# A change to a kernel

A Trainium2 kernel in raw Bass. Each change is traced through the code before it is run; then its result is given, and at the end why.

## The inputs

From the reference program:

~~~python
D_MODEL = 1024
BATCH = 1
SEQ = 1024
DEPTH = 1
CONV_CH = D_MODEL // 2
CONV_WIDTH = 31
DA_HEADS = 4
DA_HEAD_DIM = 64
DA_V_DIM = 2 * DA_HEAD_DIM
ATTN_W = DA_HEADS * DA_V_DIM
N_BRANCH = 2
COL_CONV = 2 * CONV_CH
COL_Q = DA_HEADS * 2 * DA_HEAD_DIM
COL_K = DA_HEADS * 2 * DA_HEAD_DIM
COL_V = ATTN_W
COL_GATE = N_BRANCH * D_MODEL
IN_COLS = COL_CONV + COL_Q + COL_K + COL_V + COL_GATE
N_GROUPS = 4
EXPERTS_PER_GROUP = 8
N_EXPERTS = N_GROUPS * EXPERTS_PER_GROUP
TOP_K_IN_GROUP = 2
D_EXPERT = D_MODEL // 2
Q_BLOCK = 128
ROW_BLOCK = 128
EPS = 1e-6
HEAD_DIM = 64
RWKV_HEADS = 4
RWKV_N = 64
RWKV_W = RWKV_HEADS * RWKV_N
RWKV_DECAY_RANK = 64
RWKV_AAA_RANK = 64
RWKV_GATE_RANK = 128
RWKV_LN_EPS = 64e-5
MLSTM_HEADS = 4
MLSTM_DV = 64
MLSTM_DK = 32
MLSTM_W = MLSTM_HEADS * MLSTM_DV
MLSTM_CONV = 4
MLSTM_CHUNK = 64
GATE_SOFTCAP = 15.0
SWA_Q_HEADS = 4
SWA_KV_HEADS = 2
SWA_WINDOW = 128
SWA_W = SWA_Q_HEADS * HEAD_DIM
SWA_KV_W = SWA_KV_HEADS * HEAD_DIM
FOX_HEADS = 4
def setup_inputs(seed=0):
    out = dict(first_inputs(seed))
    for name, value in second_inputs(seed + 1).items():
        if name != "x":
            out[name + "_2"] = value
    return out
def setup_inputs(seed=0):
    import zlib
    import numpy as np
    out = dict(_drawn_inputs(seed))
    spreads = {}
    factors = {'lambda_q1': 3.038,
     'b_router_group': 3.118,
     'b_router_expert': 3.335,
     'rwkv_w_up_2': 4.029,
     'rwkv_ln_b_2': 6.377,
     'mlstm_conv_b_2': 4.361,
     'mlstm_b_i_2': 8.0,
     'swa_sinks_2': 42.885,
     'ffn_conv_b_2': 5.223}
    for name, (base, spread) in spreads.items():
        noise = np.random.default_rng([zlib.crc32(name.encode()), seed]).standard_normal(out[name].shape)
        drawn = base * np.exp(spread * noise) if base else spread * noise
        out[name] = jnp.asarray(drawn.astype(out[name].dtype))
    for name, factor in factors.items():
        out[name] = (out[name] * factor).astype(out[name].dtype)
    return out
~~~

## The kernel

This version passes the check below. Parts that the changes do not touch are left out, as marked.

~~~python
import math
from contextlib import ExitStack
import numpy as np
import concourse.bass as bass
from concourse import mybir
F32 = mybir.dt.float32
F32R = mybir.dt.float32r
I32 = mybir.dt.int32
U32 = mybir.dt.uint32
ACT = mybir.ActivationFunctionType
ALU = mybir.AluOpType
AX = mybir.AxisListType.X
P = 128
S = 1024
D = 1024
NT = S // P
# ... lines 17 to 22 left out
HEADS, HD, VD = 4, 64, 128
LAM_INIT = 0.8 - 0.6 * math.exp(0.0)
GROUPS, EPG = 4, 8
EXPERTS = GROUPS * EPG
DE = 512
FT = DE // P
# ... lines 29 to 31 left out
RW = 256
CHUNK = 32
ML0, SW0, FX0, N_IN = 1024, 1800, 2312, 3084
WINDOW = 128
DFF = 2816
FFT = DFF // P
def shape_constants():
    p, j = np.arange(P)[:, None], np.arange(P)[None, :]
    same = (p // CHUNK) == (j // CHUNK)
# ... lines 41 to 61 left out
    inside = (dist >= 0) & (dist < WINDOW)
# ... lines 63 to 87 left out
def vector_places():
    places, tile, row = {}, 0, 0
    for name, n in VECTORS:
        if row + n > P:
            tile, row = tile + 1, 0
# ... lines 93 to 95 left out
class Kernel:
# ... lines 97 to 110 left out
    def sem(self, name):
        self.sems.append(self.nc.alloc_semaphore(name))
        return self.sems[-1]
# ... lines 114 to 117 left out
    def sb(self, scope, name, shape, dt=F32, side=None):
        return scope.enter_context(self.nc.sbuf_tensor(name, shape, dt, side=side))
# ... lines 120 to 128 left out
    def vec(self, name, j=0, n=1):
        tile, row, _ = self.vplaces[name]
# ... lines 131 to 133 left out
class Opening:
    PAIRS = NT // 2
    def __init__(self, K, scope, x, x_dram, room):
        self.K, self.x, self.x_dram = K, x, x_dram
        self.tiles = vector_places()[1]
        self.rows = room[:, 0, 0:self.tiles * P].rearrange("p (t n) -> p t n", n=P)
# ... lines 140 to 149 left out
        for name, n in VECTORS:
            tile, row, _ = K.vplaces[name]
# ... lines 152 to 163 left out
    def on_sync_first(self, sp):
        table, source = self.K.tables["shape_consts"], self.K.A["shape_consts"]
        sp.dma_start(table[:, 0:P], source[:, 0:P]).then_inc(self.ident_landed, 16)
        sp.dma_start(self.gain_rows[:], rows_of(self.K.A["attn_norm_g"])).then_inc(self.gain_landed, 16)
# ... lines 168 to 173 left out
        for dst, src in self.sources:
# ... lines 175 to 191 left out
        K, nc = self.K, self.K.nc
# ... lines 193 to 206 left out
        K = self.K
        act.wait_ge(self.const_landed, 16)
        for dst, name in ((K.ident_r, "ident"), (K.causal_r, "causal"), (K.causal_t_r, "causal_t")):
# ... lines 210 to 213 left out
def norm_and_turn(K, tag, x, gain, hi, lo, room, landed=None, keep=None):
# ... lines 215 to 295 left out
        self.K, self.x, self.rstd, self.gain, self.hi, self.lo, self.xn = K, x, rstd, gain, hi, lo, xn
# ... lines 297 to 450 left out
        self.K, self.x, self.rstd, self.gain, self.hi, self.lo, self.xn = K, x, rstd, gain, hi, lo, xn
# ... lines 452 to 555 left out
def project_columns(K, tag, weight, h_hi, h_lo, units, slabs, norm, w, gates=None, stores=None, beside=None):
# ... lines 557 to 567 left out
    SLOTS = 4
    stored = [K.sem(f"{tag}_stored{b}") for b in range(SLOTS)] if stores else []
    with ExitStack() as scope, nc.Block() as block:
# ... lines 571 to 635 left out
        def _(act):
            act.sem_inc(kept, 4)
            done, sent, in_slot = [4], [0], [0] * SLOTS
            def fill(n):
                if n >= U + C:
                    return
                act.wait_ge(w_gained, n + 1)
                nc.scalar.activation(w_hi[:, n % 2], w[:, n % 2], ACT.Copy).then_inc(rounded, 1)
            def keep(dst, bank, func, scale, targets):
                if targets is None:
                    nc.scalar.activation(dst, bank, func, scale=scale).then_inc(kept, 1)
                    done[0] += 1
                    return
                slot = sent[0] % SLOTS
                if in_slot[slot]:
                    act.wait_ge(stored[slot], in_slot[slot])
# ... lines 652 to 656 left out
                for target, rows in targets:
                    act.dma_start(target, staged[rows]).then_inc(stored[slot], 16)
# ... lines 659 to 670 left out
            for u, (_, out, scale, func, wait) in enumerate(units):
                if u < 2:
                    continue
                if wait is not None:
# ... lines 675 to 698 left out
            for slot, count in enumerate(in_slot):
                if count:
                    act.wait_ge(stored[slot], count)
# ... lines 702 to 740 left out
def project_first(K, h_hi, h_lo, x, conv, qkv, gates, norm, opening):
    nc = K.nc
    PAD = TAPS - 1
    A_UNITS, SLABS, B_UNITS, SLOTS = 2 * CT, 3, 2 * KT, 4
# ... lines 745 to 771 left out
    with ExitStack() as scope, nc.Block() as block:
# ... lines 773 to 858 left out
        def _(act):
            opening.fetch_pair(act, 0)
            act.sem_inc(kept, 4)
# ... lines 862 to 864 left out
            def fill(n):
                if n >= CHUNKS_BEFORE + B_UNITS:
                    return
                loads[n % 2] += 16
                act.wait_ge(landed[n % 2], loads[n % 2])
                nc.scalar.activation(w_hi[:, n % 2, 0:size(n)], w[:, n % 2, 0:size(n)], ACT.Copy).then_inc(rounded, 1)
# ... lines 871 to 935 left out
            for slot in range(SLOTS):
                act.wait_ge(stored[slot], 16 * (2 * B_UNITS // SLOTS))
# ... lines 938 to 944 left out
        def _(dve):
# ... lines 946 to 966 left out
            dve.sem_inc(convolved, 1)
            def scale(t):
                place = qkv[:, t, 0:WIDTH].rearrange("p (g n) -> p g n", g=GROUPS_QK)
                tt(place, place, rstd[:, t, :].unsqueeze(2).to_broadcast([P, GROUPS_QK, HD]), ALU.mult).then_inc(q_scaled, 1)
# ... lines 971 to 986 left out
            ts(ss[:], ss[:], 1.0 / HD, EPS, ALU.mult, ALU.add).then_inc(q_meaned, 1)
# ... lines 988 to 1017 left out
def soft_attention(K, tag, q_tiles, k_tiles, values, v_col, dv, o, paired, exps_room, turned_room, decay=None, beside=None, heads=None):
# ... lines 1019 to 1030 left out
    k_made, q_made, k_split, q_split, filled, scored, peaked, exped, combined, turned, weighed, finished = (K.sem(f"{tag}_{n}") for n in
        ("k_made", "q_made", "k_split", "q_split", "filled", "scored", "peaked", "exped", "combined", "turned", "weighed", "finished"))
    shared = K.sem(f"{tag}_shared")
    decay_landed = [K.sem(f"{tag}_decay_landed{i}") for i in range(pairs)] if decay is not None else None
    with ExitStack() as scope, nc.Block() as block:
        q1 = K.sb(scope, f"{tag}_q1", [P, 4, S], F32R)
        k1 = K.sb(scope, f"{tag}_k1", [P, 4, S], F32R)
        k2 = K.sb(scope, f"{tag}_k2", [P, 4, S], F32R)
        q2 = q1 if decay is None else K.sb(scope, f"{tag}_q2", [P, 4, S], F32R)
# ... lines 1040 to 1043 left out
        def own(x):
            return slice(x * HD, (x + 1) * HD)
        def other(x):
            return own(1 - x)
# ... lines 1048 to 1055 left out
        def slot(i, x):
            return 2 * (i % 2) + x
        def last_score(i, x):
            return 2 * (NT * i + NT - 1) + x + 1
        if beside is not None:
# ... lines 1061 to 1063 left out
            @block.gpsimd
            def _(pool):
                for _ in range(beside.TURNS):
                    beside.turn(pool)
# ... lines 1068 to 1075 stand in the diff
                        pool.dma_start(k2[(1 - x) * HD:(1 - x) * HD + 2, slot(i, x), :], decay[2 * i + x]).then_inc(decay_landed[i], 16)
                if heads is not None:
                    for h in range(2):
                        heads.load_parts(pool, h)
        @block.tensor
        def _(pe):
            mm = nc.tensor.matmul
            def scores(u, x):
                i, t = units[u]
                if t == 0:
# ... lines 1086 to 1089 left out
                    if decay is not None:
# ... lines 1091 to 1095 left out
                for b in range(0, n, HALF):
                    keys = slice(b, min(b + HALF, n))
                    mm(bank[:, keys], q1[:, slot(i, x), queries], k1[:, slot(i, x), keys], start=True, stop=False)
                    mm(bank[:, keys], q2[:, slot(i, x), queries], k2[:, slot(i, x), keys], start=False, stop=(keys.stop < n))
# ... lines 1100 to 1114 left out
            def weigh(u):
# ... lines 1116 to 1132 left out
                last.then_inc(weighed, 1)
# ... lines 1134 to 1145 left out
        def _(act):
            def round_keys(i, x):
                if i >= 2:
                    act.wait_ge(scored, last_score(i - 2, x))
                for rows in (own(x), other(x)):
                    nc.scalar.activation(k1[rows, slot(i, x), :], k_tiles[own(x), i, :], ACT.Copy).then_inc(k_made, 1)
            def round_queries(i, x):
                nc.scalar.activation(q1[own(x), slot(i, x), :], q_tiles[own(x), i, :], ACT.Copy).then_inc(q_made, 1)
                if decay is not None:
                    nc.scalar.activation(q2[own(x), slot(i, x), :], q_tiles[own(x), i, :], ACT.Copy).then_inc(q_made, 1)
# ... lines 1156 to 1162 left out
            def keep_turned(u):
                for c, (of, x, j0, count, _) in enumerate(chunks):
# ... lines 1165 to 1167 left out
                    if u >= 2:
                        act.wait_ge(weighed, u - 1)
                    nc.scalar.activation(turned_room[u % 2][x][:, j0:j0 + count, :],
                                         K.ps[:, 4 + c % 2, 0:count * P].rearrange("p (j n) -> p j n", n=P), ACT.Copy).then_inc(kept[x], 1)
            def finish(u):
                i, t = units[u]
                act.wait_ge(shared, u + 1)
                act.wait_ge(weighed, u + 1)
# ... lines 1176 to 1194 left out
        def _(dve):
# ... lines 1196 to 1203 left out
            def keep_turned(u):
                for c, (of, x, j0, count, _) in enumerate(chunks):
# ... lines 1206 to 1208 left out
                    if u >= 2:
                        dve.wait_ge(weighed, u - 1)
# ... lines 1211 to 1226 left out
            def finish(u):
                i, t = units[u]
                dve.wait_ge(weighed, u + 1)
                place = o[:, i, t * P:(t + 1) * P]
# ... lines 1231 to 1245 stand in the diff
            for u, x in ((0, 0), (0, 1), (1, 0)):
                peaks(u, x)
            for u, (i, t) in enumerate(units):
                combine(u)
                if not paired and u >= 2:
                    finish(u - 2)
                if u + 1 < len(units):
# ... lines 1253 to 1258 stand in the diff
            if not paired:
                for u in (len(units) - 2, len(units) - 1):
                    finish(u)
            dve.drain()
def merge_branches(K, gates, conv, o, room, merged, first):
# ... lines 1264 to 1275 left out
    with ExitStack() as scope, nc.Block() as block:
# ... lines 1277 to 1285 left out
        def _(sp):
            for n in range(2 * C):
# ... lines 1288 to 1295 left out
                sp.dma_start(g[:, n % RING], gates[branch, c * P:(c + 1) * P]).then_inc(gate_landed[n % RING], 16)
# ... lines 1297 to 1330 left out
            def fill(n):
                act.wait_ge(landed[n % 2], 16 * (n // 2) + 16)
                nc.scalar.activation(w_hi[:, n % 2, :], w[:, n % 2, :], ACT.Copy).then_inc(rounded, 1)
# ... lines 1334 to 1409 left out
def project_and_route(K, srcT, weight, first, x, src, rows, logits, left, experts):
# ... lines 1411 to 1419 left out
    with ExitStack() as scope, nc.Block() as block:
# ... lines 1421 to 1508 left out
        def _(act):
# ... lines 1510 to 1525 left out
            for t in range(NT):
# ... lines 1527 to 1529 left out
                act.sem_inc(squared, 1)
# ... lines 1531 to 1579 left out
class ExpertWeights:
    SLOTS = 12
    def __init__(self, K):
        self.K = K
# ... lines 1584 to 1593 left out
    def load(self, sp, name, e, slots, free=None, split=None):
        weight = self.K.A[name][0][e:e + 1] if isinstance(e, int) else self.K.A[name][0][bass.ds(e, 1)]
        for j, slot in enumerate(slots):
            if split is not None:
                sp.wait_ge(split, free + j)
            if name == "w_down_e":
                dst, src = self.rooms[slot], weight.rearrange("e (p k) n -> p (e k) n", k=FT)[:, j, :]
            else:
                dst = self.rooms[slot].rearrange("p (k n) -> p k n", k=2)
                src = weight.rearrange("e (p k) n -> p (e k) n", k=KT)[:, 2 * j:2 * j + 2, :]
            sp.dma_start(dst, src).then_inc(self.landed[slot], 16)
# ... lines 1605 to 1618 left out
def choose_experts(K, logits, weights, dest, expert_of_block, pairs, index, experts, expert_rows):
# ... lines 1620 to 1623 left out
    with ExitStack() as scope, nc.Block(no_gpsimd_drain=True) as block:
        sb = lambda name, shape, dt=F32: K.sb(scope, f"c_{name}", shape, dt)
# ... lines 1626 to 1633 left out
        both = sb("both", [P, 2, NT, EXPERTS])
        gap, share = sb("gap", [P, NT]), sb("share", [P, NT])
        count_i, padded = sb("count_i", [P, EXPERTS], I32), sb("padded", [P, EXPERTS])
        ends, begins, ones = sb("ends", [P, EXPERTS]), sb("begins", [P, EXPERTS]), sb("ones", [P, EXPERTS])
# ... lines 1638 to 1760 left out
        def _(act):
            nc.scalar.activation(counters[:, 0], K.const("before"), ACT.Copy).then_inc(counting, 1)
            nc.scalar.activation(counters[:, 1], K.const("ones"), ACT.Copy).then_inc(counting, 1)
# ... lines 1764 to 1783 left out
def run_experts(K, rows, index, expert_of_block, pairs, results, experts, cleared, z_first):
    nc, A = K.nc, K.A
    SLOTS, PARTS, LEAD, GROUP = ExpertWeights.SLOTS, 8, 4, 4
# ... lines 1787 to 1793 left out
    with ExitStack() as scope, nc.Block() as block:
# ... lines 1795 to 1811 left out
        def _(pool):
            def gather(n, b):
                nc.gpsimd.tensor_copy(pick[:, b, :], index[:, bass.ds(n, 1)]).then_inc(picked, 1)
                pool.wait_ge(picked, n + 1)
                pool.sem_inc(fetching, 1)
# ... lines 1817 to 1831 left out
        def _(sp):
            used = sp.value_load(pairs[0:1, 0:1], min_val=1, max_val=BLOCKS // 2)
            sp.wait_ge(gathered[0], 16)
            def load(name, block, i, b, j):
                n, slot, _ = stream(i, b, j)
# ... lines 1837 to 1932 left out
        def _(act):
# ... lines 1934 to 1938 left out
            def round_step(i, b, j):
                n, slot, part = stream(i, b, j)
# ... lines 1941 to 2049 left out
def project_and_up(K, o_mlstm, gate_rows, yT, src, xn, first, out, rows):
# ... lines 2051 to 2067 left out
    at = {step: n for n, step in enumerate(order)}
# ... lines 2069 to 2077 left out
    with ExitStack() as scope, nc.Block() as block:
# ... lines 2079 to 2193 left out
        def _(pe):
# ... lines 2195 to 2210 left out
            def row(t):
# ... lines 2212 to 2383 left out
            def fill(n):
                if n >= len(order):
                    return
                j, m = order[n]
                if m in SUM_OF:
                    act.wait_ge(summed, 4 * j + SUM_OF[m] + 1)
                else:
                    act.wait_ge(u_landed[j % 2], 32 * (j // 2) + 32)
                if n >= RING:
                    act.wait_ge(made, n - RING + 1)
                elif n == 0:
                    act.wait_ge(w_split, LAST_W)
                else:
                    act.wait_ge(lows_done, 1)
                copy(ring(n)[0], left(j, m)).then_inc(rounded, 1)
# ... lines 2399 to 2552 left out
            def fill(n):
                if n >= len(order):
                    return
                dve.wait_ge(rounded, n + 1)
                hi, lo = ring(n)
                tt(lo, left(*order[n]), hi.bitcast(F32), ALU.subtract).then_inc(split, 1)
# ... lines 2559 to 2690 left out
        self.K, self.sums, self.k = K, sums, 0
# ... lines 2692 to 2722 left out
def ffn_down(K, f, head, rows, first, sums, y, src, out):
    nc, A = K.nc, K.A
    weight, gain_row = A["ffn_w_down_2"][0], A["norm_ffn_post_2"]
    DEPTH, SLOTS, H = FFT // 2, 4, NT // 2
# ... lines 2727 to 2736 left out
    with ExitStack() as scope, nc.Block() as block:
# ... lines 2738 to 2826 left out
        def _(act):
            def fill(n):
                i, k = steps[n]
                b = n % SLOTS
                if n >= SLOTS:
                    act.wait_ge(chunked, n - SLOTS + 1)
                if n >= 2:
                    act.wait_ge(landed[b], 16 * ((n - 2) // SLOTS + 1))
                nc.scalar.activation(w_hi[:, b, :], raw(n), ACT.Copy).then_inc(rounded, 1)
                if 2 <= n < FFT:
                    act.wait_ge(row_landed[n % SLOTS], 16 * ((n - 2) // SLOTS + 1))
                if 2 <= i <= 5:
                    act.wait_ge(formed, n - 2 * DEPTH + 1)
                nc.scalar.activation(s_hi[:, b, :], operand(i, k), ACT.Copy).then_inc(rounded, 1)
            def square(c, t, values):
                nc.scalar.activation(junk[:], values, ACT.Square, accum_out=ss[:, c, t:t + 1])
                act.drain()
                act.sem_inc(squared, 1)
# ... lines 2845 to 2872 left out
        def _(dve):
            tt, stt = nc.vector.tensor_tensor, nc.vector.scalar_tensor_tensor
            def form(n):
# ... lines 2876 to 2879 left out
                out, one, other, op = {5: (a21, a21, a22, ALU.add), 6: (a11, a21, a11, ALU.subtract),
                                       7: (a21, a22, a11, ALU.subtract), 3: (a12, a12, a11, ALU.subtract)}[PRODUCTS[i]]
                dve.drain()
                tt(out, one, other, op).then_inc(formed, 1)
# ... lines 2884 to 2964 left out
        self.K, self.gates, self.raw, self.mqk, self.decay, self.rise = K, gates, raw, mqk, decay, rise
# ... lines 2966 to 2971 left out
        for rows, target in ((slice(64, 68), self.decay), (slice(32, 36), self.rise)):
# ... lines 2973 to 2998 left out
        K, nc, g = self.K, self.K.nc, self.gates
# ... lines 3000 to 3018 left out
            nc.vector.tensor_tensor_scan(g[0:68, 0, :], K.const("ones")[0:68, 0:1].to_broadcast([68, S]), g[0:68, 2, :], 0.0,
                                         ALU.mult, ALU.add).then_inc(self.summed, 1)
# ... lines 3021 to 3029 left out
class MixerGates:
    def __init__(self, K, scope, Z, R, jobs):
        self.K, self.Z, self.R, self.jobs = K, Z, R, jobs
# ... lines 3033 to 3035 left out
    def on_sync_first(self, sp):
        Z, R = self.Z, self.R
        for name in ("fox_q", "fox_k"):
            sp.dma_start(Z[name][:], R[name].rearrange("(j p) t -> p j t", p=P)).then_inc(self.saved, 16)
        sp.dma_start(Z["values"][:, :, 0:2 * RW], R["values"].rearrange("(t p) n -> p t n", p=P)[:, :, 0:2 * RW]).then_inc(self.saved, 16)
# ... lines 3041 to 3047 left out
    def on_tensor(self, pe, m):
        K = self.K
        if m == 24:
            for i in range(NT):
                mm = K.nc.tensor.transpose(K.ps[:, 6, 4 * i:4 * i + 4], self.Z["keys"][:, i * P:(i + 1) * P], K.const("ident")[0:4, 0:4])
            mm.then_inc(self.turned, 1)
    def on_vector(self, dve, m):
        K, nc = self.K, self.K.nc
# ... lines 3056 to 3063 left out
            nc.vector.tensor_copy(K.mlstm_keys[:], K.ps[:, 6, 0:4 * NT])
    def on_scalar(self, act, m):
        if m in (4, 8):
# ... lines 3067 to 3082 stand in the diff
        mass = K.sb(scope, f"{tag}_mass", [P, 3])
        share = K.sb(scope, f"{tag}_share", [P, 2])
        def place(m):
            t = m % NT
            return m // NT, t, max(t - 1, 0), min(t + 1, 2) * P, m % 2, m % 3
        def score_bank(m):
            return K.ps[:, m % 3, 0:place(m)[3] + 1]
        def turn_bank(m):
            return K.ps[:, 3 + m % 2, 0:place(m)[3]]
        def out_bank(m):
# ... lines 3093 to 3117 stand in the diff
                                 skip_group_check=True)
                nc.tensor.matmul(score_bank(m)[:, 0:width], qh[:, h % 2, t * P:(t + 1) * P], kh[:, h % 2, first * P:(t + 1) * P],
                                 start=False, stop=True, skip_group_check=True).then_inc(scored, 1)
            def turn_weights(m):
# ... lines 3122 to 3127 left out
            def weigh(m):
# ... lines 3129 to 3132 left out
                if m == 0:
                    pe.wait_ge(v_landed, 16)
                at = h * DV + v_col
                for j in range(width // P):
                    mm = nc.tensor.matmul(out_bank(m), pT[:, s, j * P:(j + 1) * P], v[:, first + j, at:at + DV],
                                          start=(j == 0), stop=(j == width // P - 1))
                mm.then_inc(weighed, 1)
# ... lines 3140 to 3144 left out
                turn_weights(m)
                if m > 0:
                    weigh(m - 1)
                beside.on_tensor(pe, m)
# ... lines 3149 to 3156 stand in the diff
                nc.vector.tensor_reduce(low[:, r:r + 1], score_bank(m), AX, ALU.max, negate=True).then_inc(peaked, 1)
            def rate(m):
                s, r = m % 2, m % 3
# ... lines 3160 to 3171 left out
        def _(act):
# ... lines 3173 to 3180 left out
            def keep_turned(m):
                act.wait_ge(turned, m + 1)
                if m >= 2:
                    act.wait_ge(weighed, m + NT)
                nc.scalar.activation(pT[:, m % 2, 0:place(m)[3]], turn_bank(m), ACT.Copy).then_inc(turned_kept, 1)
            def finish(m):
                h, t, _, _, s, _ = place(m)
                act.wait_ge(rated, m + 1)
                act.wait_ge(weighed, m + NT + 2)
# ... lines 3190 to 3201 left out
class MlstmHeads:
    LOADS = 16 * 9
    def __init__(self, K, scope, tag, R):
        self.R = R
        self.q, self.k = (K.sb(scope, f"{tag}_{n}", [P, 2, S], F32R, side="right") for n in ("q", "k"))
        self.loaded = [K.sem(f"{tag}_loaded{b}") for b in range(2)]
    def load_parts(self, pool, h):
        x, DK = h % 2, 32
        for n, (q_part, k_part) in enumerate((("hi", "hi"), ("lo", "hi"), ("hi", "lo"), ("lo", "lo"))):
            rows, source = slice(n * DK, (n + 1) * DK), slice(h * DK, (h + 1) * DK)
            pool.dma_start(self.q[rows, x, :], self.R[f"q_{q_part}"][source, :]).then_inc(self.loaded[x], 16)
            pool.dma_start(self.k[rows, x, :], self.R[f"k_{k_part}"][source, :]).then_inc(self.loaded[x], 16)
    def load_rise(self, pool, h, rise):
        pool.dma_start(rise[0:2, h % 2, :], self.R["rise"][h:h + 1].rearrange("o c s -> (o c) s")).then_inc(self.loaded[h % 2], 16)
def mlstm_attention(K, tag, heads, values, v_col, o, o_col, turning, turned_to):
    nc = K.nc
    HM, DV = 4, 64
    NC = len(CHUNKS)
    loads, loaded, q, k = heads.LOADS, heads.loaded, heads.q, heads.k
    filled, staged, scored, exped, mixed, weighed, stored, begun = (K.sem(f"{tag}_{n}") for n in
# ... lines 3222 to 3237 left out
    with ExitStack() as scope, nc.Block() as block:
        rise = K.sb(scope, f"{tag}_rise", [P, 2, S], F32R)
        ones = K.sb(scope, f"{tag}_ones", [P, P], F32R)
# ... lines 3241 to 3246 left out
        def _(pool):
            for h in range(HM):
# ... lines 3249 to 3252 left out
                if h == 0:
                    pool.wait_ge(filled, 1)
                heads.load_rise(pool, h, rise)
                pool.wait_ge(weighed, 8 * h + 8)
                nc.gpsimd.tensor_copy(vs[:, x, :, 0:DV], values[:, :, h * DV + v_col:(h + 1) * DV + v_col]).then_inc(staged, 1)
        @block.tensor
        def _(pe):
            mm = nc.tensor.matmul
            pe.sem_inc(weighed, 16)
            pe.sem_inc(scored, 2 * NC)
# ... lines 3263 to 3266 left out
            pe.wait_ge(filled, 1)
            pe.wait_ge(o_kept, 2)
            def scores(i, x, chunks):
                for c, j, q0, n in chunks:
                    if c == 0:
                        pe.wait_ge(loaded[x], i * loads + loads)
# ... lines 3273 to 3280 left out
            def weigh(i, x, tiles):
                for t in tiles:
# ... lines 3283 to 3291 left out
                    last.then_inc(weighed, 1)
# ... lines 3293 to 3303 left out
        def _(act):
            act.wait_ge(o_turned, 1)
            nc.scalar.activation(turned_to[:, 0, :], K.ps[:, 4:6, :].rearrange("p c n -> p (c n)"), ACT.Copy).then_inc(o_kept, 1)
            def exps(i, x, chunks):
                for c, j, q0, n in chunks:
                    act.wait_ge(scored, i * (2 * NC) + (NC * x + c + 2 * NC + 1))
                    act.sem_inc(begun, 1)
# ... lines 3311 to 3319 left out
        def _(dve):
            nc.vector.tensor_scalar(rise[:], K.const("ones")[:, 0:1].unsqueeze(2).to_broadcast([P, 2, S]), 0.0, None, ALU.mult)
            nc.vector.tensor_copy(ones[:], K.const("ones"))
            nc.vector.memset(vs[:, :, :, DV:2 * DV], 1.0)
            dve.drain()
            dve.sem_inc(filled, 1)
            dve.sem_inc(stored, 2)
            dve.sem_inc(mixed, 3)
# ... lines 3328 to 3335 left out
            def rate(i, x, tiles):
                for t in tiles:
                    total, floor = K.ps[:, 6 + t % 2, DV:DV + 1], size[:, t % 2:t % 2 + 1]
                    dve.wait_ge(weighed, i * 16 + (8 * x + t + 17))
                    dve.sem_inc(begun, 1)
# ... lines 3341 to 3348 left out
            def step(i, x, more):
                late, early = chunks_of(1), chunks_of(0)
# ... lines 3351 to 3390 left out
class RwkvGates:
    ORDER = (6, 7, 2, 3, 0, 1, 4, 5)
    def __init__(self, K, scope, z, zm, W, scratch, pad):
        self.K, self.z, self.zm, self.W, self.scratch, self.pad = K, z, zm, W, scratch, pad
        (self.loaded, self.mixed, self.squashed, self.projected, self.gated, self.squares, self.rooted, self.summed, self.cumulated,
         self.exped, self.spent) = (K.sem(f"rg_{n}") for n in ("loaded", "mixed", "squashed", "projected", "gated", "squares", "rooted",
# ... lines 3397 to 3401 left out
        self.rows = K.sb(scope, "rm_rows", [P, CHUNK, CHUNK])
# ... lines 3403 to 3408 left out
    def on_tensor(self, pe, u):
        K, nc, zm = self.K, self.K.nc, self.zm
# ... lines 3411 to 3419 left out
        if u == 3:
            pe.wait_ge(self.loaded, 64)
# ... lines 3422 to 3434 left out
        if u == 15:
            pe.wait_ge(self.spent, 1)
            each_bank(lambda j: self.g_up[:, j * P:(j + 1) * P], lambda j, tokens: zm[:, 7, tokens]).then_inc(self.projected, 1)
# ... lines 3438 to 3452 left out
    def on_scalar(self, act, n):
        K, nc, zm, A = self.K, self.K.nc, self.zm, self.K.A
# ... lines 3455 to 3457 left out
        if n == 0:
            act.dma_start(self.up[0:64, :], A["rwkv_w_up_2"].rearrange("o k n -> (o k) n")).then_inc(self.loaded, 16)
            act.dma_start(self.up[64:P, :], A["rwkv_a_up_2"].rearrange("o k n -> (o k) n")).then_inc(self.loaded, 16)
            act.dma_start(self.g_up[:], A["rwkv_g_up_2"].rearrange("o k n -> (o k) n")).then_inc(self.loaded, 16)
            act.dma_start(K.tables["rwkv_consts"][:], A["rwkv_consts"]).then_inc(self.loaded, 16)
# ... lines 3463 to 3465 left out
        if n == 2:
            act.wait_ge(self.mixed, 2)
            nc.scalar.activation(zm[0:64, 6, :], zm[0:64, 6, :], ACT.Tanh).then_inc(self.squashed, 1)
            nc.scalar.activation(zm[:, 7, :], zm[:, 7, :], ACT.Sigmoid).then_inc(self.squashed, 1)
# ... lines 3470 to 3487 left out
        if n == 16:
            act.wait_ge(self.projected, 3)
            act.wait_ge(self.spent, 1)
            for j in range(2):
                nc.scalar.activation(self.W["g"][:, j, :], self.banks()[:, j, :], ACT.Copy).then_inc(self.gated, 1)
# ... lines 3493 to 3499 left out
        if n == 20:
            act.wait_ge(self.m_saved, 16 * 8)
            act.dma_start(self.rows[:], self.scratch["minus"]).then_inc(self.m_loaded, 16)
    def on_sync(self, sp):
        sp.wait_ge(self.solved, 1)
        sp.dma_start(self.scratch["inverse"], self.inverse()).then_inc(self.t_saved, 16)
# ... lines 3506 to 3508 left out
    def on_vector(self, dve, kept):
        K, nc, z, zm, W = self.K, self.K.nc, self.z, self.zm, self.W
# ... lines 3511 to 3513 left out
        def mix(place):
# ... lines 3515 to 3519 left out
            for j in range(tile, tile + 2):
                stt(zm[:, j, :], zm[:, j, :], K.vec("rwkv_mu_2", j), z[:, j, 1:S + 1], ALU.mult, ALU.add).then_inc(self.mixed, 1)
# ... lines 3522 to 3567 left out
        tt(W["bonus"], self.banks(), v, ALU.mult).then_inc(self.spent, 1)
        nc.vector.tensor_copy(W["whole"][:], c[:, :, CHUNK - 1::CHUNK])
        dve.drain()
        dve.wait_ge(self.loaded, 64)
# ... lines 3572 to 3580 left out
    def on_vector_last(self, dve):
        nc, rows, inv = self.K.nc, self.rows, self.inverse()
# ... lines 3583 to 3587 left out
        for t in range(1, CHUNK):
            dve.drain()
            nc.vector.tensor_tensor(prod[:, 0:t, 0:t], rows[:, t, 0:t].unsqueeze(1).to_broadcast([P, t, t]),
                                    inv[:, 0:t, 0:t], ALU.mult)
            dve.drain()
# ... lines 3593 to 3605 stand in the diff
        ("prepared", "centred", "taken", "summed", "varied", "rooted", "rated", "spread", "whitened", "finished"))
    with ExitStack() as scope, nc.Block() as block:
        centre = K.sb(scope, "rf_centre", [P, P])
# ... lines 3609 to 3611 left out
        sb = lambda name, shape: K.sb(scope, f"rs_{name}", shape)
        solve = sb("solve", [P, H * NT, CHUNK])
        bk = sb("bk", [P, 2, 2, H, N])
        vt = sb("vt", [P, 2, H, N])
        xk = sb("xk", [P, H, 2 * N])
        uw = sb("uw", [P, 2, H, 2 * N])
        m2, n12 = sb("m2", [P, H, P]), sb("n12", [P, 2, H, P])
        grow, add = sb("grow", [P, 2, 4, 2, N]), sb("add", [P, 2, 4, 2, N])
        eye = sb("eye", [P, N])
        q = sb("q", [P, 2, 2, P])
        own = sb("own", [P, 2, 2, P])
        state = sb("state", [P, 2, 2, N])
        beside = beside_of(scope)
        b, k, v, kk, r = W["b"], zm[:, 2:4, :], zm[:, 4:6, :], W["kk"], zm[:, 0:2, :]
# ... lines 3626 to 3638 left out
        @block.sync
        def _(sp):
            sp.dma_start(rel[:], K.A["rel_bias_2"]).then_inc(band_landed, 16)
            sp.dma_start(K.tables["mixer_consts"][:], K.A["mixer_consts"]).then_inc(band_landed, 16)
# ... lines 3643 to 3648 stand in the diff
            sp.wait_ge(band_saved, 16)
# ... lines 3650 to 3655 stand in the diff
            mm = nc.tensor.matmul
            def by_token(t):
                pe.wait_ge(add_kept, t)
                for n, src in enumerate((b, k, v, kk)):
                    for j in range(2):
                        last = nc.tensor.transpose(K.ps[:, n // 2, (n % 2) * RW + j * P:(n % 2) * RW + (j + 1) * P],
# ... lines 3662 to 3776 left out
        def _(act):
# ... lines 3778 to 3787 left out
            for t in range(NT + 2):
                if t < NT:
                    act.wait_ge(turned, t + 1)
                    copy(bk[:, t % 2], K.ps[:, 0, :].rearrange("p (s h n) -> p s h n", s=2, h=H)).then_inc(tokens_kept, 1)
                    copy(vt[:, t % 2], K.ps[:, 1, 0:RW].rearrange("p (h n) -> p h n", h=H)).then_inc(tokens_kept, 1)
                    copy(xk[:, :, N:2 * N], K.ps[:, 1, RW:2 * RW].rearrange("p (h n) -> p h n", h=H)).then_inc(tokens_kept, 1)
                    beside.on_scalar(act, ("tokens", t))
                    act.wait_ge(crossed, t + 1)
                    copy(xk[:, :, 0:N], heads(0, N)).then_inc(x_kept, 1)
# ... lines 3797 to 3799 left out
                if t < NT:
                    act.wait_ge(solved, t + 1)
                    copy(uw[:, t % 2], heads(1, 2 * N), -1.0).then_inc(uw_kept, 1)
# ... lines 3803 to 3805 left out
                if t < NT:
                    act.wait_ge(summed, t + 1)
                    copy(own[:, t % 2], pair(5, P)).then_inc(own_kept, 1)
# ... lines 3809 to 3814 stand in the diff
                pool.drain()
                nc.gpsimd.tensor_tensor(out[:, :, tokens(t)], yc[:, t % 2], W["g"][:, :, tokens(t)], ALU.mult).then_inc(finished, 1)
        @block.vector
        def _(dve):
            tt = nc.vector.tensor_tensor
            nc.vector.memset(state[:, 0], 0.0).then_inc(s_kept, 1)
            tt(eye[:], K.const("ident")[:, 0:N], K.const("ident")[:, N:2 * N], ALU.add)
            nc.vector.scalar_tensor_tensor(centre[:], K.const("pair"), -1.0 / N, K.const("ident"), ALU.mult, ALU.add).then_inc(prepared, 1)
            for j in range(2):
                nc.vector.tensor_scalar(W["bonus"][:, j, :], W["bonus"][:, j, :], K.vec("rwkv_ln_b_2", j), None, ALU.add)
# ... lines 3825 to 3827 left out
            def keep_state(t, g):
# ... lines 3829 to 3832 left out
                for j in range(2):
                    last = nc.vector.scalar_tensor_tensor(state[:, (n + 1) % 2, j], pair(7, N)[:, j], W["whole"][:, j, n:n + 1],
                                                          add[:, t % 2, g, j], ALU.mult, ALU.add)
                last.then_inc(s_kept, 1)
            def vary(t):
                dve.wait_ge(f_summed, t + 1)
                nc.vector.tensor_scalar(rstd[:, t % 2], pair(5, 2, 2 * P), 1.0 / N, 64e-5, ALU.mult, ALU.add).then_inc(varied, 1)
# ... lines 3840 to 3849 left out
            for t in range(NT + 2):
# ... lines 3851 to 3871 left out
                if t < NT:
# ... lines 3873 to 3875 left out
                    tt(grow[:, t % 2], moves(0), eye[:].unsqueeze(1).unsqueeze(1).to_broadcast([P, 4, 2, N]), ALU.add).then_inc(grow_kept, 1)
# ... lines 3877 to 3886 left out
def first_block(K, x, weights, dest, z_scope, w_sums):
    x_dram = K.A["x"].rearrange("o s d -> (o s) d")
    rows, results = K.dram("expert_rows", (S, D)), K.dram("expert_results", (ROWS, D))
    gates = K.dram("branch_gates", (2, D, S))
# ... lines 3891 to 3926 left out
def mixers(K, x, combining, h_hi, h_lo, z_first, h_scope, y_scope):
    nc = K.nc
    both = ("hi", "lo")
    R = {name: K.dram(name, (RW, S)) for name in ("fox_q", "fox_k", "swa_q", "swa_k", "mlstm_o")}
    R["values"], R["band"] = K.dram("mixer_values", (S, 3 * RW)), K.dram("window_band", (4, 3 * P))
    mlstm = {f"{r}_{part}": K.dram(f"mlstm_{r}_{part}", (P, S)) for r in "qk" for part in both}
    decay, mlstm["rise"] = K.dram("fox_decay", (4, 2, S)), K.dram("mlstm_rise", (4, 2, S))
    scratch = {n: K.dram(f"rwkv_{n}", (P, CHUNK, CHUNK)) for n in ("minus", "inverse")}
    targets = {name: [[(R[name][j * P:(j + 1) * P], slice(0, P))] for j in range(2)] for name in ("fox_q", "fox_k", "swa_q", "mlstm_o")}
    targets["swa_k"] = [[(R["swa_k"][(2 * g + r) * HD:(2 * g + r + 1) * HD], slice(g * HD, (g + 1) * HD)) for g in range(2) for r in range(2)]]
    targets["values"] = R["values"]
    with ExitStack() as scope:
        sb = lambda name, shape: K.sb(scope, name, shape)
        gates = sb("z_gates", [P, 3, S])
        Z = {"mlstm": sb("z_mlstm", [P, 2, 3 + S])}
        K.tables["rwkv_consts"] = sb("rwkv_table", [P, K.A["rwkv_consts"].shape[1]])
        with ExitStack() as inner:
            z, zm = K.sb(inner, "z_rwkv", [P, 8, 1 + S]), x
            Z["rwkv"] = z
            W = {"kk": K.sb(inner, "rwkv_kk", [P, 2, S]), "whole": K.sb(inner, "rwkv_whole", [P, 2, S // CHUNK])}
            units, slabs, stores = mixer_columns(Z, targets)
            with ExitStack() as shadow:
                beside = RwkvGates(K, shadow, z, zm, W, scratch, Z["mlstm"][:, :, 0:3])
                gathered = z[:].rearrange("p j n -> p (j n)")[:, 0:8 * D].rearrange("p (t c n) -> p t c n", c=2, n=D)
                norm = CombinedNorm(K, "n3", x, K.row_squares, K.vec("norm_mix_pre_2", 0, KT), h_hi, h_lo, gates[:, 0:2, :],
                                    gathered, gates[:, 2, :], *combining)
                project_columns(K, "z", K.A["w_in_2"], h_hi, h_lo, units, slabs, norm, z_first,
                                gates=(gates[:, 0, :], beside.row_bias, beside.bias_landed), stores=stores, beside=beside)
            h_scope.close()
            K.recycle()
            yT, o_mlstm = K.sb(y_scope, "yT", [P, KT, S], side="right"), K.sb(y_scope, "o_mlstm", [P, NT, RW], side="right")
# ... lines 3958 to 3965 stand in the diff
        spent = x[:].rearrange("p t d -> p (t d)")
        Z["values"] = spent[:, 0:NT * 3 * RW].rearrange("p (t n) -> p t n", n=3 * RW)
        values = Z["values"]
        with ExitStack() as fox_scope:
            Z["fox_q"], Z["fox_k"] = K.sb(fox_scope, "z_fox_q", [P, 2, S]), yT[:, 2:4, :]
            with ExitStack() as inner:
                Z["keys"] = gates[0:4, 2, :]
# ... lines 3973 to 3979 stand in the diff
            exps = [[tiles_of(gates[:, 0, :]), tiles_of(gates[:, 1, :])], [tiles_of(gates[:, 2, :]), tiles_of(Z["mlstm"][:, 0, 0:S])]]
            flat = o_mlstm[:].rearrange("p t n -> p (t n)")
            turned = [[tiles_of(yT[:, 4 + n, :]) for n in range(2)], [tiles_of(flat[:, n * S:(n + 1) * S]) for n in range(2)]]
            soft_attention(K, "fx", Z["fox_q"][:], Z["fox_k"], values, RW, HD, yT[:, 6:8, :], False, exps, turned, decay=decay, heads=heads)
        mlstm_attention(K, "ml", heads, values, 0, o_mlstm, 0, o, yT[:, 4:6, :])
    K.recycle()
    return yT, o_mlstm, R["mlstm_o"].rearrange("(j p) t -> p j t", p=P)
def build(nc, A, out):
    with ExitStack() as ctx:
        K = Kernel(nc, A, out, ctx)
# ... lines 3990 to 3993 left out
        with ExitStack() as scope:
# ... lines 3995 to 3999 left out
            yT, o_mlstm, gate_rows = mixers(K, x, (weights, dest, results, x_kept), h_hi, h_lo, z_first, h_scope, y_scope)
        with ExitStack() as scope:
            xn, first = K.sb(scope, "u_xn", [P, 2, S]), K.sb(scope, "u_first", [P, 2, HALF])
            f_rows = K.dram("ffn_rows", (DFF, S))
            project_and_up(K, o_mlstm, gate_rows, yT, x_kept, xn, first, x_mixed, f_rows)
# ... lines 4005 to 4014 left out
def kernel(**inputs):
# ... lines 4016 to 4021 left out
    for name, a in given.items():
        arrays[f"in_{name}_dram"] = a
        A[name] = nc.dram_tensor(f"in_{name}_dram", a.shape, mybir.dt.from_np(a.dtype), kind="ExternalInput").ap()
# ... lines 4025 to 4028 left out
~~~

## The check

Each version is built for the chip and then run in the instruction-level simulator with its race detector on. The run must end, and the outputs must be finite and agree with the reference within bounds. A version can fail by a data race, a semaphore race, a deadlock, NaN or inf, wrong values, a read of memory that it has not written, or a refusal by the build. The simulator fills memory that was never written with NaN and refuses most reads of bytes that still belong to an earlier tile.

## Change 1, to the kernel above

~~~diff
--- before.py
+++ after.py
@@ -1068,8 +1068,8 @@
         if decay is not None:
             @block.gpsimd
             def _(pool):
-                pool.wait_ge(filled, 1)
                 for i in range(pairs):
+                    pool.wait_ge(filled, min(i + 1, 2))
                     for x in range(2):
                         if i >= 2:
                             pool.wait_ge(scored, last_score(i - 2, x))
@@ -1231,15 +1231,14 @@
                 nc.vector.tensor_copy(place, share_bank(u))
                 dve.drain()
                 nc.vector.tensor_tensor(place, out_bank(u), place, ALU.mult).then_inc(finished, 1)
-            def fill(dst, value):
+            def fill(dst, value, i):
                 ones = K.const("ones")[0:HD, 0:1].to_broadcast([HD, S])
-                for n in range(4):
-                    nc.vector.tensor_scalar(dst[other(n % 2), n, :], ones, value, None, ALU.mult)
-            fill(k2, 0.0)
+                for x in range(2):
+                    last = nc.vector.tensor_scalar(dst[other(x), slot(i, x), :], ones, value, None, ALU.mult)
+                return last
+            fill(k2, 0.0, 0).then_inc(filled, 1)
             if decay is not None:
-                fill(q2, 1.0)
-            dve.drain()
-            dve.sem_inc(filled, 1)
+                fill(q2, 1.0, 0)
             for x in range(2):
                 split_keys(0, x)
                 split_queries(0, x)
@@ -1253,6 +1252,10 @@
                     peaks(u + 1, 1)
                 if u + 2 < len(units):
                     peaks(u + 2, 0)
+                if u == 0:
+                    fill(k2, 0.0, 1).then_inc(filled, 1)
+                if u == 1 and decay is not None:
+                    fill(q2, 1.0, 1)
                 keep_turned(u)
                 if 2 <= t <= 5 and i + 1 < pairs:
                     (split_queries if t % 2 else split_keys)(i + 1, (t - 2) // 2)
@@ -3067,16 +3070,15 @@
             n = (m - 4) // 4
             src, scale, *_ = self.jobs[n]
             self.K.nc.scalar.activation(self.hi[:, n, :], src, ACT.Copy, scale=scale).then_inc(self.rounded, 1)
-def window_attention(K, tag, q_rows, k_rows, v_rows, v, v_col, o, o_col, beside):
+def window_attention(K, tag, early, q_rows, k_rows, v_rows, v, v_col, o, o_col, beside):
     nc = K.nc
     dk, DV, N, M = HD, 64, 2 * NT, 4 * NT
     loaded = [K.sem(f"{tag}_loaded{x}") for x in range(2)]
     scored, peaked, exped, rated, turned, turned_kept, weighed, stored = (K.sem(f"{tag}_{n}") for n in
         ("scored", "peaked", "exped", "rated", "turned", "turned_kept", "weighed", "stored"))
-    v_landed, rows_filled = K.sem(f"{tag}_v_landed"), K.sem(f"{tag}_rows_filled")
+    v_landed = K.sem(f"{tag}_v_landed")
     with ExitStack() as scope, nc.Block() as block:
-        qh = K.sb(scope, f"{tag}_q", [P, 2, S])
-        kh = K.sb(scope, f"{tag}_k", [P, 2, S])
+        qh, kh = early
         p = K.sb(scope, f"{tag}_p", [P, 3, 2 * P + 1])
         pT = K.sb(scope, f"{tag}_pT", [P, 2, 2 * P])
         low = K.sb(scope, f"{tag}_low", [P, 3])
@@ -3093,25 +3095,21 @@
             return K.ps[:, 5 + 2 * (m % 2), 0:DV]
         @block.sync
         def _(sp):
-            for i in range(2):
-                for x in range(2):
-                    row = (i * 2 + x) * dk
-                    sp.wait_ge(weighed, i * N + NT * x + 1)
-                    sp.dma_start(qh[0:dk, x, :], q_rows[row:row + dk, :]).then_inc(loaded[x], 16)
-                    sp.dma_start(kh[0:dk, x, :], k_rows[row:row + dk, :]).then_inc(loaded[x], 16)
-                    if i == 0 and x == 0:
-                        sp.dma_start(v[:, :, v_col:v_col + 4 * DV], v_rows).then_inc(v_landed, 16)
-                if i == 0:
-                    beside.on_sync_first(sp)
+            sp.dma_start(v[:, :, v_col:v_col + 4 * DV], v_rows).then_inc(v_landed, 16)
+            beside.on_sync_first(sp)
+            for x in range(2):
+                row = (2 + x) * dk
+                sp.wait_ge(weighed, N + NT * x + 1)
+                sp.dma_start(qh[0:dk, x, :], q_rows[row:row + dk, :]).then_inc(loaded[x], 16)
+                sp.dma_start(kh[0:dk, x, :], k_rows[row:row + dk, :]).then_inc(loaded[x], 16)
             beside.on_sync_last(sp)
         @block.tensor
         def _(pe):
             pe.sem_inc(weighed, NT + 1)
-            pe.wait_ge(rows_filled, 2)
             def scores(m):
                 h, t, first, width, *_ = place(m)
-                if t == 0:
-                    pe.wait_ge(loaded[h % 2], 32 * (h // 2 + 1))
+                if t == 0 and h >= 2:
+                    pe.wait_ge(loaded[h % 2], 32)
                 if m >= 3:
                     pe.wait_ge(exped, m - 2)
                 nc.tensor.matmul(score_bank(m), K.const("flip"), K.window_bias[:, h, 2 * P - width:2 * P + 1], start=True, stop=False,
@@ -3149,8 +3147,6 @@
             weigh(M - 1)
         @block.vector
         def _(dve):
-            for rows in (qh, kh):
-                nc.vector.memset(rows[dk:P], 0.0).then_inc(rows_filled, 1)
             def peaks(m):
                 r = m % 3
                 dve.wait_ge(scored, m + 1)
@@ -3593,13 +3589,14 @@
             nc.vector.tensor_reduce(inv[:, 0:t, t], prod[:, 0:t, 0:t], AX, ALU.add)
         dve.drain()
         dve.sem_inc(self.solved, 1)
-def rwkv_chunks(K, zm, W, scratch, y, band_rows, out, beside_of):
+def rwkv_chunks(K, zm, W, scratch, y, band_rows, out, beside_of, first_heads):
     nc = K.nc
     H, N = 4, 64
     (turned, tokens_kept, scored, masked, crossed, x_kept, solved, uw_kept, queried, q_kept, moved, grow_kept, add_kept, summed,
      own_kept, stepped, s_kept, y_ready, y_kept, solve_loaded) = (K.sem(f"rs_{n}") for n in
         ("turned", "tokens_kept", "scored", "masked", "crossed", "x_kept", "solved", "uw_kept", "queried", "q_kept", "moved", "grow_kept", "add_kept",
          "summed", "own_kept", "stepped", "s_kept", "y_ready", "y_kept", "solve_loaded"))
+    heads_landed = K.sem("wb_heads_landed")
     band_landed, spread_out, band_kept, band_saved, bias_landed = (K.sem(f"wb_{n}") for n in
         ("landed", "spread", "kept", "saved", "bias_landed"))
     prepared, centred, taken, f_summed, varied, rooted, rated, spread, whitened, finished = (K.sem(f"rf_{n}") for n in
@@ -3643,6 +3640,10 @@
             for c in range(4):
                 sp.dma_start(solve[chunk_rows(c)],
                              scratch["inverse"].rearrange("(c u) t s -> c t u s", c=4)[c]).then_inc(solve_loaded, 16)
+            early, q_rows, k_rows = first_heads
+            for x in range(2):
+                sp.dma_start(early[0][0:HD, x, :], q_rows[x * HD:(x + 1) * HD, :]).then_inc(heads_landed, 16)
+                sp.dma_start(early[1][0:HD, x, :], k_rows[x * HD:(x + 1) * HD, :]).then_inc(heads_landed, 16)
             sp.wait_ge(solve_loaded, 64)
             sp.wait_ge(band_kept, 1)
             sp.dma_start(band_rows, band[:]).then_inc(band_saved, 16)
@@ -3650,6 +3651,7 @@
             sp.dma_start(K.window_bias[:, :, 0:2 * P], bass.AP(band_rows.tensor, 0, [[1, P], [3 * P, 4], [1, 2 * P]])).then_inc(bias_landed, 16)
             sp.dma_start(K.window_bias[:, :, 2 * P:2 * P + 1], K.A["swa_sinks_2"].to_broadcast([P, 4]).unsqueeze(2), allow_slow_non_contiguous=True).then_inc(bias_landed, 16)
             beside.on_sync(sp)
+            sp.wait_ge(heads_landed, 64)
             sp.wait_ge(bias_landed, 32)
         @block.tensor
         def _(pe):
@@ -3809,6 +3811,9 @@
                 beside.on_scalar(act, ("end", t))
         @block.gpsimd
         def _(pool):
+            for rows in first_heads[0]:
+                nc.gpsimd.memset(rows[HD:P], 0.0)
+            pool.drain()
             for t in range(NT):
                 pool.wait_ge(whitened, t + 1)
                 nc.gpsimd.tensor_tensor(yc[:, t % 2], yc[:, t % 2], W["bonus"][:, :, tokens(t)], ALU.add)
@@ -3958,8 +3963,10 @@
             K.tables["mixer_consts"] = K.sb(scope, "mixer_table", [P, K.A["mixer_consts"].shape[1]], side="right")
             K.window_bias = K.sb(scope, "window_bias", [P, 4, 2 * P + 1], side="right")
             Z["mlstm_qk"] = o_mlstm[:].rearrange("p t n -> p (t n)").rearrange("p (j s) -> p j s", s=S)
+            early = yT[:, 4:6, :], yT[:, 6:8, :]
             rwkv_chunks(K, zm, W, scratch, zm[:, 6:8, :], R["band"], yT[:, 0:2, :],
-                        lambda inside: RowGates(K, inside, gates, Z["mlstm"], Z["mlstm_qk"], decay, mlstm["rise"]))
+                        lambda inside: RowGates(K, inside, gates, Z["mlstm"], Z["mlstm_qk"], decay, mlstm["rise"]),
+                        (early, R["swa_q"], R["swa_k"]))
         K.recycle()
         K.mlstm_keys = K.sb(scope, "mlstm_keys", [P, 4 * NT], side="right")
         o = K.sb(scope, "o_soft", [P, NT, RW], side="right")
@@ -3973,7 +3980,7 @@
                 jobs = [(Z["mlstm_qk"][:, j, :], scale, *(mlstm[f"{r}_{part}"] for part in both))
                         for j, (r, scale) in enumerate((("q", 32 ** -0.5), ("k", 1.0)))]
                 beside = MixerGates(K, inner, Z, R, jobs)
-                window_attention(K, "sw", R["swa_q"], R["swa_k"], R["values"].rearrange("(t p) n -> p t n", p=P)[:, :, 2 * RW:3 * RW],
+                window_attention(K, "sw", early, R["swa_q"], R["swa_k"], R["values"].rearrange("(t p) n -> p t n", p=P)[:, :, 2 * RW:3 * RW],
                                  values, 2 * RW, o, 0, beside)
             heads = MlstmHeads(K, scope, "ml", mlstm)
             tiles_of = lambda ap: ap.rearrange("p (j n) -> p j n", n=P)
~~~

### Trace

1. The diff, hunk by hunk.
 - `soft_attention` pool: `wait_ge(filled, 1)` before the loop becomes `wait_ge(filled, min(i + 1, 2))` per pair.
 - DVE `fill(dst, value, i)` now writes two slots per call. `k2` pair 0 increments `filled`, and the drain plus `sem_inc` are gone. Slots 2 and 3 are filled inside the unit loop: `k2` at u==0, `q2` at u==1.
 - `window_attention`: `qh, kh = early`; `rows_filled` and its memsets are removed; the sync loads of heads 0 and 1 are removed; the PE waits for `loaded` only when h>=2, at 32.
 - `rwkv_chunks`: new `first_heads`, new `heads_landed`, four DMAs on sync, a final wait for 64, and pool memsets of rows 64..127.
 - `mixers`: `early` = `yT[:, 4:6, :]`, `yT[:, 6:8, :]`, passed to both.

2. Who reads the filled halves of `k2`? The PE's `mm(... q2[slot], k2[slot] ...)` reads all 128 partitions. DVE `split_keys` and ACT write `own(x)` parts. `fill` writes `other(x)` at `slot(i, x)` = 2*(i%2)+x. The old code wrote `other(n % 2)` for n = 0..3, and n%2 equals x, so the bytes are the same. For i=0 these are slots 0 and 1; for i=1, slots 2 and 3.

3. How does the PE know that the fills are done? Its waits at t==0 lie in left-out lines 1086 to 1095. With decay, the printed structure suggests `k_split`, `q_split` and `decay_landed`. `decay_landed[i]` follows a pool wait on `filled`. For i=0: `fill(k2, 0.0, 0).then_inc(filled, 1)` is attached to the second tensor_scalar. Is the first, at x=0, covered? VectorE's queue is strict FIFO, and the Trainium skill's VectorE page says that the next operation does not start until the pipe empties, but also that this is not a data-visibility fence. Completion of the second after the first in one in-order engine is what other passing code relies on: `last.then_inc(s_kept, 1)` in `keep_state` covers two instructions. So in-order completion carries the count for a cross-engine waiter.

4. `q2` pair 0: `fill(q2, 1.0, 0)` carries no increment. DVE then runs `split_keys(0, x)` and `split_queries(0, x)`, whose increments come later on the same in-order queue. The PE's waits on `k_split`/`q_split` before the first score then cover the fill, if those waits are among the left-out lines; the names and the data need make such waits necessary, because the PE reads the split residues.

5. Pair 1, `q2`: filled at u==1, after `combine(1)` and `peaks(3, 0)`. The first splits of pair 1 come at `2 <= t <= 5`: t=2 `split_keys(1,0)`, t=3 `split_queries(1,0)`, t=4 and t=5 for x=1. u=1 (t=1) precedes t=2, so these fills precede all pair 1 splits on DVE. If units run pair by pair (`last_score` = 2*(NT*i + NT-1)+x+1 fits u = NT*i+t), pair 1 starts at u=8. The PE waits for the splits of pair 1, and the fills are earlier.

6. Does a DVE fill race with another engine on slots 2 and 3? ACT writes `q2[own(x), slot]`, a disjoint half from `other(x)`. The pool's decay DMA writes `k2[(1-x)*HD : +2, slot(i, x)]`, which is inside `other(x)`; for i=1 it waits `filled >= 2`, whose increment is at u==0. For i=0 it waits 1. Without `x` dependence, both slots of a pair are filled before either DMA. With two pairs (four heads), i goes no further than 1. For `decay is None`, `q2 = q1` and `fill(k2, 0.0, 1)` still runs; the PE uses the DVE splits, as above. There, Opening's caller may have more pairs (4 heads with two halves gives i to 3): slots 2 and 3 keep their zeros in `other(x)`, which `split_keys` does not touch if it writes own rows only.

7. But for `decay is None`, `q2 = q1`: `q1[other(x)]` multiplies k1's other half. ACT writes `k1` in both `own(x)` and `other(x)`, and q1's other half is the residue from `split_queries`. `k2` other is zero. Unaffected. `filled` in the None case: semaphore is incremented to 2 with a PE wait possibly at 1 in left-out lines. If the PE waited `filled >= 1` once, it would pass after pair 0, and pair 1 is closed by splits.

8. Deadlock through pool? Pool waits 2 after i=0's DMAs; DVE's u==0 step needs `combine(0)` and `peaks(1,1)`, `peaks(2,0)`, which need pair 0 scores and `decay_landed[0]`, already issued. `heads.load_parts` is later and is needed only by the next block. No cycle.

9. Are slots 2 and 3 read before the fill? The PE issues pair 1 scores only from unit 8 on. DVE's `peaks(u+2, 0)` at u=0 touches unit 2. No earlier read exists. A new same-engine neighbour question: `fill` writes slots no DVE neighbour reads, and the fill reads only the constant `ones`. At t=2 `split_keys(1,0)` writes `own(0)`, disjoint.

10. `early` space and life. `yT` is `[P, KT, S]` F32 on the right, KT=8. `rwkv_chunks` gives `out` = `yT[:, 0:2, :]`. Columns 2:4 are later `Z["fox_k"]`, loaded by `on_sync_first`. Columns 4:6 are `turned[0]` (`yT[:, 4 + n, :]`) and mlstm's `turned_to`; 6:8 is soft_attention's `o`. All follow window_attention's Block. Is yT 4:8 used inside rwkv_chunks? RowGates receives gates, `Z["mlstm"]` and `Z["mlstm_qk"]` = `o_mlstm`. Not yT. `yT` dtype defaults to F32, as `qh` did; shape `[P, 2, S]` matches.

11. Was yT's room freed safely? It is allocated after `h_scope.close()` and `K.recycle()`, after the project block; rwkv's writes land in a later Block. Previous users finished at the block's end. The tile is written first by memset (rows 64..127) and DMA (rows 0..63); together all 128 partitions.

12. Memset on pool: `rows[HD:P]` of a `[P, 2, S]` view, partitions 64..127, SBUF, legal; float 0.0. `pool.drain()` follows, and the Block's end orders it before window_attention's PE reads. Does it delay pool's `yc` add? Only in time.

13. DRAM sources: `R["swa_q"]` and `R["swa_k"]` are stored in project_columns by `act.dma_start(target, ...).then_inc(stored[slot], 16)`, and ACT waits `stored[slot]` for all slots before the block ends. So the reads in the next block are ordered. Row slices: head 0 is `q_rows[0:64]`, head 1 is `q_rows[64:128]`; the old row (0*2+x)*64 is the same. k likewise.

14. `heads_landed`: 4 DMAs × 16 = 64, waited on at the end of sync. Only 64 is waited, so partial counts do not matter. Semaphore count: `heads_landed` added, `rows_filled` removed; they are not simultaneously live if recycle frees them. rwkv_chunks has 20+1+5+10 semaphores without the gate ones. The free count is unseen, and +1 is small.

15. Queue effect: sync issues these four before `wait_ge(solve_loaded, 64)`; nothing blocks.

16. window sync: `weighed` starts at NT+1 = 9 from PE. New loads wait `N + NT*x + 1` = 17 + 8x. For x=0, 17 means 8 weighs, m=0..7 done: head 0 complete. Are head 0's scores complete too? Weigh(7) follows score(7). x=1: 25, i.e. 16 weighs. Same formula as before with i=1. `loaded[x]` now gets 2×16=32; PE waits 32 for h=2, 3. The old i==0 count is gone, consistent.

17. Writers: the sync DMA of `v[:, :, v_col:]` and `beside.on_sync_first` now go without the wait of `weighed >= 1` and 9. Those waits were satisfied by `pe.sem_inc(weighed, NT + 1)` and guarded nothing. `values` lies in `spent` = x; `zm` was x in rwkv_chunks, finished in the earlier Block. `on_sync_first` writes `fox_k` = yT 2:4, disjoint from 4:8. `Z["values"][:, :, 0:512]` is disjoint from `v_col` 512. Does MixerGates or window_attention's `o` write yT 4:8? `o` is `o_soft`; MixerGates' hi/lo lie in unseen lines 3033-3035, built from scope. Its unchanged constructor could not name yT except through Z (`fox_k`, 2:4).

18. PE's removed `wait_ge(rows_filled, 2)`: the zeros come from the prior Block. The bias in `score_bank` also comes from there. V loaded: `v_landed` at m==0 remains. Removed from DVE: memsets before `peaks`; nothing else hangs on them.

19. Weighing. The riskiest access is the PE's read of the `q2` fill, which has no increment of its own; `split_queries` later on the in-order VectorE queue closes it. Next is the read of `early` without a semaphore, closed by `sp.wait_ge(heads_landed, 64)`, `pool.drain()` and the Block end. Unseen lines 1086 to 1095 leave a residue: where the PE waits for the splits. No fault was found, so the forecast is a pass.

Verdict before the run: it passes the check (chance of passing: 84 in 100).

### Result

The version passed the check. It also gave the right result on a Trainium2 chip.

## Why change 1 passed

A near version failed with a data race:

~~~text
RaceCondition: Serialization hazard (Pool instruction with Q7 core 0 writing SBUF partitions 64-79 then Pool instruction with Q7 core 4 writing SBUF partitions 64-79): the earlier instruction is Pool instruction #243 and engine Pool is only synchronized with Pool instructions through #241 when the current instruction issues; two Q7 cores both reading, or both writing, the same 16 SBUF partitions at the same time can corrupt data and hang the Pool engine (seen on trn2 hardware). Make the Pool engine wait for the earlier instruction's completion before it issues the current one.
Earlier instruction:
[cut]
~~~

From that version to this one:

~~~diff
--- before.py
+++ after.py
@@ -1069,6 +1069,6 @@
             @block.gpsimd
             def _(pool):
-                pool.wait_ge(filled, 1)
                 for i in range(pairs):
+                    pool.wait_ge(filled, min(i + 1, 2))
                     for x in range(2):
                         if i >= 2:
@@ -1232,13 +1232,12 @@
                 dve.drain()
                 nc.vector.tensor_tensor(place, out_bank(u), place, ALU.mult).then_inc(finished, 1)
-            def fill(dst, value):
+            def fill(dst, value, i):
                 ones = K.const("ones")[0:HD, 0:1].to_broadcast([HD, S])
-                for n in range(4):
-                    nc.vector.tensor_scalar(dst[other(n % 2), n, :], ones, value, None, ALU.mult)
-            fill(k2, 0.0)
+                for x in range(2):
+                    last = nc.vector.tensor_scalar(dst[other(x), slot(i, x), :], ones, value, None, ALU.mult)
+                return last
+            fill(k2, 0.0, 0).then_inc(filled, 1)
             if decay is not None:
-                fill(q2, 1.0)
-            dve.drain()
-            dve.sem_inc(filled, 1)
+                fill(q2, 1.0, 0)
             for x in range(2):
                 split_keys(0, x)
@@ -1254,4 +1253,8 @@
                 if u + 2 < len(units):
                     peaks(u + 2, 0)
+                if u == 0:
+                    fill(k2, 0.0, 1).then_inc(filled, 1)
+                if u == 1 and decay is not None:
+                    fill(q2, 1.0, 1)
                 keep_turned(u)
                 if 2 <= t <= 5 and i + 1 < pairs:
@@ -3811,4 +3814,5 @@
             for rows in first_heads[0]:
                 nc.gpsimd.memset(rows[HD:P], 0.0)
+            pool.drain()
             for t in range(NT):
                 pool.wait_ge(whitened, t + 1)
~~~

The easiest place to break is the Pool queue in `rwkv_chunks`. `nc.gpsimd.memset(rows[HD:P], 0.0)` starts at partition 64, so core 0 writes partitions 64-79. The next Pool compute instruction is the `yc` add into `yc[:, t % 2]`, which starts at partition 0, so core 4 writes 64-79. The buffers differ; the partitions are the same, and with no wait between them the times can overlap. `pool.wait_ge(whitened, t + 1)` waits for whitening, not for the memsets. The added `pool.drain()` makes Pool wait for them.

The near version lacks only that line on this queue, and its message names this pairing: core 0, then core 4, both writing 64-79. Instruction #243 is likely the second memset and the current one the first `yc` add; the cut message does not show it. Its other differing hunks, the `filled` and `fill` edits, are not on this path. The two memsets both start at 64, so their core maps agree.

The Trainium skill's GPSIMD page adds that consecutive Pool instructions are no barrier between the cores. The chip run gave the right result; no chip run of the near version is shown.

The trace in hindsight. The forecast was right, but the deciding risk was not seen. Step 12 came to the right line and asked "Does it delay pool's `yc` add? Only in time." That order is what the line is for: start 64 against start 0 puts cores 0 and 4 on partitions 64-79. Step 12 credits the drain only toward the PE's reads, and step 19 ranks "the PE's read of the `q2` fill" as riskiest; the near version's failure lay on Pool.

`weighed` 9, 17 and 25, `heads_landed` 64 and `loaded` 32 all recount.

Steps 3, 4, 5 and 7 rest on left-out PE waits, step 14 on an unseen semaphore total, step 17 on unseen MixerGates lines. The pass settles these for this build.

To carry over. When a change adds a Pool compute instruction whose operand starts at another partition than its Pool neighbour's, map the Q7 cores from each start partition and look for a drain or completion wait between them, even when the buffers differ.
